# A change to a kernel

A Trainium2 kernel in raw Bass. Each change is traced through the code before it is run; then its result is given, and at the end why.

## The inputs

From the reference program:

~~~python
D_MODEL = 1024
BATCH = 1
SEQ = 256
DEPTH = 1
PLE_DIM = 256
EPS = 1e-6
GLA_HEADS = 4
GLA_DK = 128
GLA_DV = 256
GLA_QK_W = GLA_HEADS * GLA_DK
GLA_V_W = GLA_HEADS * GLA_DV
GLA_RANK = 16
GLA_TAU = 16.0
GLA_CHUNK = 64
ATT_GROUPS = ((128, 1), (512, 4), (2048, 16))
ATT_HEADS_PER_GROUP = 4
ATT_HEAD_DIM = 64
ATT_HEADS = ATT_HEADS_PER_GROUP * len(ATT_GROUPS)
ATT_W = ATT_HEADS * ATT_HEAD_DIM
ATT_OUT_W = ATT_HEADS_PER_GROUP * ATT_HEAD_DIM
ROT_DIM = ATT_HEAD_DIM // 4
ROPE_THETA = 500000.0
N_EXPERTS = 32
TOP_K = 4
D_EXPERT = D_MODEL
SWIGLU_ALPHA = 1.702
SWIGLU_LIMIT = 7.0
IN_SPLITS = (GLA_QK_W, GLA_QK_W, GLA_V_W, GLA_V_W, 2 * GLA_RANK, ATT_W, ATT_W, ATT_W, D_MODEL, D_MODEL)
IN_COLS = sum(IN_SPLITS)
kernel_name = 'hybrid_gla_dilated_moe_encoder'
_drawn_inputs = setup_inputs
def setup_inputs(seed: int = 0) -> dict:
    key = jax.random.key(seed)
    ks = jax.random.split(key, 24)
    f32 = jnp.float32
    nrm = lambda kk, shape, scale: jax.random.normal(kk, shape, f32) * scale
    gain = lambda kk, shape: 1.0 + 0.02 * jax.random.normal(kk, shape, f32)
    return {
        'x': nrm(ks[0], (BATCH, SEQ, D_MODEL), 1.0),
        'p': nrm(ks[1], (DEPTH, BATCH, SEQ, PLE_DIM), 1.0),
        'positions': jnp.tile(jnp.arange(SEQ, dtype=jnp.int32)[None, :], (BATCH, 1)),
        'norm_mix': gain(ks[2], (DEPTH, D_MODEL)),
        'w_in': nrm(ks[3], (DEPTH, D_MODEL, IN_COLS), D_MODEL ** -0.5),
        'gla_fgate_up': nrm(ks[4], (DEPTH, 2, GLA_RANK, GLA_QK_W), GLA_RANK ** -0.5),
        'gla_fgate_bias': nrm(ks[5], (DEPTH, 2, GLA_QK_W), 0.1),
        'gla_out_norm': gain(ks[6], (DEPTH, GLA_HEADS, GLA_DV)),
        'w_branch_gla': nrm(ks[7], (DEPTH, GLA_V_W, D_MODEL), GLA_V_W ** -0.5),
        'w_branch_attn': nrm(ks[8], (DEPTH, ATT_OUT_W, D_MODEL), ATT_OUT_W ** -0.5),
        'w_out': nrm(ks[9], (DEPTH, D_MODEL, D_MODEL), D_MODEL ** -0.5),
        'norm_ffn': gain(ks[10], (DEPTH, D_MODEL)),
        'router_w': nrm(ks[11], (DEPTH, D_MODEL, N_EXPERTS), D_MODEL ** -0.5),
        'router_b': nrm(ks[12], (DEPTH, N_EXPERTS), 0.01),
        'expert_w1': nrm(ks[13], (DEPTH, N_EXPERTS, D_MODEL, 2 * D_EXPERT), D_MODEL ** -0.5),
        'expert_b1': nrm(ks[14], (DEPTH, N_EXPERTS, 2 * D_EXPERT), 0.01),
        'expert_w2': nrm(ks[15], (DEPTH, N_EXPERTS, D_EXPERT, D_MODEL), D_EXPERT ** -0.5),
        'expert_b2': nrm(ks[16], (DEPTH, N_EXPERTS, D_MODEL), 0.01),
        'norm_ple': gain(ks[17], (DEPTH, D_MODEL)),
        'ple_gate_w': nrm(ks[18], (DEPTH, D_MODEL, D_MODEL), D_MODEL ** -0.5),
        'ple_proj': nrm(ks[19], (DEPTH, PLE_DIM, D_MODEL), PLE_DIM ** -0.5),
        'norm_final': gain(ks[20], (D_MODEL,)),
    }
def setup_inputs(seed=0):
    import zlib
    import numpy as np
    out = dict(_drawn_inputs(seed))
    spreads = {}
    factors = {'gla_out_norm': 3.437,
     'expert_b1': 8.0,
     'expert_b2': 8.0,
     'norm_ple': 152.118,
     'norm_final': 25.695}
    for name, (base, spread) in spreads.items():
        noise = np.random.default_rng([zlib.crc32(name.encode()), seed]).standard_normal(out[name].shape)
        drawn = base * np.exp(spread * noise) if base else spread * noise
        out[name] = jnp.asarray(drawn.astype(out[name].dtype))
    for name, factor in factors.items():
        out[name] = (out[name] * factor).astype(out[name].dtype)
    return out
~~~

## The kernel

This version passes the check below. Parts that the changes do not touch are left out, as marked.

~~~python
from contextlib import ExitStack
import math
import numpy as np
import concourse.bass as bass
from concourse import mybir
F32 = mybir.dt.float32
BF16 = mybir.dt.bfloat16
I32 = mybir.dt.int32
U32 = mybir.dt.uint32
ALU = mybir.AluOpType
ACT = mybir.ActivationFunctionType
AX = mybir.AxisListType.X
P = 128
D = 1024
SEQ = 256
NT = SEQ // P
KC = D // P
EPS = 1e-6
BANK = 512
GH, DK, DV = 4, 128, 256
RANK = 16
TAU = 16.0
CH = 64
NCH = SEQ // CH
AH, HD, GROUPS = 4, 64, 3
# ... lines 26 to 32 left out
NE, TOPK = 32, 4
# ... lines 34 to 38 left out
C_Q, C_K = 0, GH * DK
C_V = C_K + GH * DK
C_R = C_V + GH * DV
C_LOW = C_R + GH * DV
# ... lines 43 to 46 left out
SLABS = [(C_LOW, 2 * RANK, True), (C_Q, 512, True), (C_K, 512, True), (C_V, 512, False), (C_V + 512, 512, False),
         (C_QA, 512, False), (C_QA + 512, 512, False), (C_QA + 1024, 512, False),
         (C_VA, 512, False), (C_VA + 512, AW - 512, False), (C_R, 512, False), (C_R + 512, 512, False),
         (C_GA, 512, True), (C_GA + 512, 512, True), (C_GB, 512, True), (C_GB + 512, 512, True)]
# ... lines 51 to 54 left out
def build(nc, x, p, positions, norm_mix, w_in, fgate_up, fgate_bias, out_norm, w_gla, w_att, w_out, norm_ffn,
          router_w, router_b, w1, b1, w2, b2, norm_ple, ple_gate_w, ple_proj, norm_final, out):
    with ExitStack() as ctx:
        def sb(name, shape, dt=F32):
            return ctx.enter_context(nc.sbuf_tensor(name, shape, dt))
        def sem(name):
            return ctx.enter_context(nc.semaphore(name))
        RING = sb("RING", [P, WSLOTS, 2048])
        ringf = RING[:, :, :].rearrange("p s n -> p (s n)")
        AREA = sb("AREA", [P, 96 * 256])
        def at(kib, n):
            return AREA[:, kib * 256:kib * 256 + n]
# ... lines 67 to 70 left out
        W_A = slot(0, KC * D).rearrange("p (k n) -> p k n", k=KC)
# ... lines 72 to 92 left out
        X = at(0, 2048).rearrange("p (t d) -> p t d", t=NT)
        H = at(8, 2048).rearrange("p (t d) -> p t d", t=NT)
        HT = at(16, 2048).rearrange("p (k s) -> p k s", k=KC)
        QK_T = at(24, 2048)
        YT = at(24, 2048).rearrange("p (k s) -> p k s", k=KC)
        V = at(32, 2048).rearrange("p (t d) -> p t d", t=NT)
        R = at(40, 2048).rearrange("p (t d) -> p t d", t=NT)
        GA = at(48, 2048).rearrange("p (k s) -> p k s", k=KC)
        GB = at(56, 2048).rearrange("p (k s) -> p k s", k=KC)
        QKA = at(64, 3072).rearrange("p (t f) -> p t f", t=NT)
        VA = at(76, 1536).rearrange("p (t f) -> p t f", t=NT)
        AM = at(82, 1536).bitcast(I32).rearrange("p (t j) -> p t j", t=NT)
        W_B = at(88, 2048).rearrange("p (k n) -> p k n", k=2)
# ... lines 106 to 124 stand in the diff
        TRI = sb("TRI", [P, P])
        MF = sb("MF", [P, CH])
        MB = sb("MB", [P, CH])
        IOS = sb("IOS", [P, CAP])
        IO32 = sb("IO32", [P, NE])
        UB = sb("UB", [NE, D])
        VEC = slot(6, P)[0:40, :]
        COL = sb("COL", [P, 40])
        RW = sb("RW", [P, KC, NE])
        RB = sb("RB", [1, NE])
# ... lines 135 to 137 left out
        SS = sb("SS", [P, 16])
        POSI = sb("POSI", [P, NT], I32)
# ... lines 140 to 145 left out
        MX = sb("MX", [P, 4 * 8])
        LOG = sb("LOG", [P, NT, NE])
        TOP = sb("TOP", [P, NT, 8])
        TOPI = sb("TOPI", [P, NT, 8], U32)
        TOPF = sb("TOPF", [P, NT, 8])
        TW = sb("TW", [P, NT, 8])
        GATES = sb("GATES", [P, NT, NE])
        SEL = sb("SEL", [P, NT, NE])
        RANKS = sb("RANKS", [P, NT, NE])
        GATT = sb("GATT", [NE, SEQ])
        CNT = sb("CNT", [P, 1])
# ... lines 157 to 160 left out
        PS = ctx.enter_context(nc.psum_tensor("PS", [P, 8, BANK], F32))
        def bank(i, n=BANK, base=0):
            return PS[:, i, base:base + n]
# ... lines 164 to 173 stand in the diff
        vec_turned, cols_ready = sem("vec_turned"), sem("cols_ready")
        slab_done, slab_act, slab_dve, sil = sem("slab_done"), sem("slab_emptied_act"), sem("slab_emptied_dve"), sem("r_sigmoid")
        z_done, z_read, z_abs, lse_part, g_cum = sem("z_done"), sem("z_read"), sem("z_abs"), sem("z_log"), sem("g_cum")
        diff, expd, expd_used = sem("gla_diff"), sem("gla_exp"), sem("gla_exp_used")
        qt_ready, kst_ready, scores_done, st_ready = sem("qt_ready"), sem("kst_ready"), sem("gla_scores"), sem("st_ready")
        kst_turned, kstok_ready, kv_done, state_ready = sem("kst_turned"), sem("kstok_ready"), sem("kv_done"), sem("state_ready")
        o_done, o_sq, y_ready = sem("o_done"), sem("o_squares"), sem("y_ready")
        ang_ready, trig, rotated = sem("ang_ready"), sem("trig_ready"), sem("rotated")
        qka_turned, qkat_ready = sem("qka_turned"), sem("qkat_ready")
        att_s, att_masked, att_max, att_exp, att_prob = (sem(n) for n in ("att_scores", "att_masked", "att_max", "att_exp", "att_prob"))
        att_t, pt_ready, att_o, yat_ready = sem("att_turned"), sem("pt_ready"), sem("att_out"), sem("yat_ready")
        a_done, a_used, b_done, m_ready = sem("branch_a_done"), sem("branch_a_used"), sem("branch_b_done"), sem("merged")
        mix_done, x_mixed = sem("mix_done"), sem("x_mixed")
        p_turned, ptt_ready, pp_done, pp_ready = sem("p_turned"), sem("ptt_ready"), sem("pp_done"), sem("pp_ready")
        log_done, log_read, logits_max, top_exp = sem("log_done"), sem("log_read"), sem("top_ready"), sem("top_exp")
        sel_ready, rank_done, gatt_done, gatt_ready, b2_done = (sem(n) for n in ("sel_ready", "rank_done", "gatt_done", "gatt_ready", "b2_done"))
        flag_ready, b1p_ready, b2_added = sem("flag_ready"), sem("b1p_ready"), sem("b2_added")
        land = [sem(f"w_land{s}") for s in range(WSLOTS)]
        w_used = sem("w_used")
        onehot, gd_ready, tg_done, gt_ready = sem("onehot_ready"), sem("gd_ready"), sem("gd_turned"), sem("gt_ready")
        ga_done, ht_ready, hid_done, gate_in = sem("gathered"), sem("hte_ready"), sem("hid_done"), sem("gate_ready")
# ... lines 195 to 201 stand in the diff
                count[s.name] = count.get(s.name, 0) + 1
                ins.then_inc(s, 1)
                eng.wait_ge(s, count[s.name])
# ... lines 205 to 214 left out
                    body(q)
            eng.nop()
# ... lines 217 to 257 stand in the diff
                        eng.dma_start(RING[:, s, :], w1[0, e, s * P:(s + 1) * P, :]).then_inc(land[s], 16)
                    else:
                        eng.dma_start(RING[:, s, :].rearrange("p (a n) -> p a n", a=2),
                                      w2[0, e, (s - 8) * 2 * P:(s - 7) * 2 * P, :].rearrange("(a p) n -> p a n", p=P)
                                      ).then_inc(land[s], 16)
# ... lines 263 to 269 stand in the diff
                with eng.Fori(first, NE) as e:
                    for s in range(WSLOTS):
                        n = q * NE + e
# ... lines 273 to 276 left out
                        else:
# ... lines 278 to 288 stand in the diff
            step(eng.memset(UB[:, :], 0.0), u_zero)
            step(eng.memset(IDENT[:, :], 0.0))
# ... lines 291 to 298 left out
            for h in range(2):
                rows = slice(CH * h, CH * h + CH)
                step(eng.affine_select(out=MF[rows, :], in_=MF[rows, :], compare_op=ALU.is_ge, fill=0.0, base=0,
                                       pattern=[[1, CH]], channel_multiplier=-1))
                step(eng.affine_select(out=MB[rows, :], in_=MB[rows, :], compare_op=ALU.is_gt, fill=0.0, base=0,
                                       pattern=[[-1, CH]], channel_multiplier=1))
            step(eng.iota(IOS[:, :], pattern=[[1, CAP]], base=0, channel_multiplier=0, allow_small_or_imprecise_dtypes=True))
# ... lines 306 to 322 stand in the diff
                eng.wait_ge(slab_done, i + 1)
# ... lines 324 to 328 left out
            eng.wait_ge(z_done, 1)
            for c in range(8):
                ins = act(G_B0[:, c * SEQ:(c + 1) * SEQ], bank(4 + c // 2, SEQ, c % 2 * SEQ), ACT.Identity,
                          bias=COL[:, 32 + c:33 + c])
# ... lines 333 to 364 left out
            for t in range(NT):
                for h in range(GH):
                    step(act(YJUNK[:, 0:DV], PS[:, 4 + 2 * t + h // 2, h % 2 * DV:h % 2 * DV + DV], ACT.Square,
                             accum_out=SS[:, 4 + GH * t + h:5 + GH * t + h]), o_sq)
            eng.wait_ge(inv_ready, 2)
# ... lines 370 to 372 left out
            for n in range(6):
                eng.wait_ge(qka_turned, n + 1)
                step(act(QKAT[:, 2 * n:2 * n + 2, :].rearrange("p c s -> p (c s)"), bank(4 + n % 4), ACT.Copy), qkat_ready)
            def gates_a(i):
                b = slab_banks(i)
                dst = (GA, GA, GB, GB)[i - 12][:, 4 * (i % 2):4 * (i % 2) + 4, :]
                step(act(dst.rearrange("p k s -> p (k s)"), pair(b), ACT.Sigmoid), slab_act)
            def soft(h):
                for t in range(NT):
# ... lines 382 to 385 left out
                    step(act(PROB[t], SCO[t], ACT.Exp, scale=HD ** -0.5, bias=MX[:, 8 + u:9 + u],
                             accum_out=MX[:, 16 + u:17 + u]), att_exp)
# ... lines 388 to 403 left out
            soft(3)
# ... lines 405 to 420 stand in the diff
                act(SIG, GATE, ACT.Sigmoid, scale=ALPHA).then_inc(sig_ready, 1)
            def a_copy(n):
                eng.wait_ge(at_done, n)
                past(eng, oe_done, n - 1)
                act(AT, bank(5), ACT.Copy).then_inc(at_ready, 1)
            def out_copy(n):
                eng.wait_ge(oe_done, n)
                past(eng, sc_done, 2 * n - 2)
                act(OUTE, bank(4), ACT.Copy).then_inc(oe_ready, 1)
            def moe(q):
                def one(i):
# ... lines 432 to 435 left out
                    act(GT.rearrange("p e t s -> p (e t s)"), bank(4), ACT.Copy).then_inc(gt_ready, 1)
# ... lines 437 to 443 left out
                    one(i)
# ... lines 445 to 456 stand in the diff
            tt, ts, stt = eng.tensor_tensor, eng.tensor_scalar, eng.scalar_tensor_tensor
            def invert(s, n):
                step(ts(s, s, 1.0 / n, EPS, ALU.mult, ALU.add))
                step(eng.reciprocal(s, s), inv_ready)
                inverted[0] += 1
                eng.wait_ge(rms_ready, inverted[0])
# ... lines 463 to 467 left out
            def turn_copy(use, dst, col):
                for j in range(4):
                    eng.wait_ge(turned, 4 * use + j + 1)
                    step(tt(dst[:, 2 * j:2 * j + 2, :], bank(4 + j).rearrange("p (c s) -> p c s", c=2),
                            COL[:, col + 2 * j:col + 2 * j + 2].unsqueeze(2).broadcast_to([P, 2, SEQ]), ALU.mult), turn_read)
# ... lines 473 to 479 stand in the diff
            step(eng.tensor_copy(COL[:, :], bank(7, 40)), cols_ready)
            turn_copy(0, HT, 0)
            eng.wait_ge(slab_done, 1)
            step(eng.tensor_copy(LOWT[:, :], PS[0:2 * RANK, 0, 0:SEQ]), slab_dve)
            eng.wait_ge(pos_in, 16)
# ... lines 485 to 515 left out
            step(stt(out=G_B0, in0=G_B0, scalar=0.0, in1=G_B1, op0=ALU.min, op1=ALU.subtract))
            half = GH * SEQ
# ... lines 518 to 523 stand in the diff
            two = lambda v: v.rearrange("p (d f) -> p d f", d=2)
            def difference(refs, sign):
                for d in range(2):
                    b = chunks(G_B1, d)
                    ref = b[:, :, refs[d]:refs[d] + 1].broadcast_to([P, GH * NCH, CH])
                    x0, x1 = (b, ref) if sign > 0 else (ref, b)
# ... lines 530 to 553 stand in the diff
            for t in range(NT):
                t1, t2 = heads[:, t, :, 0:HALF], heads[:, t, :, HALF:ROT]
                cos, sin = (CS[:, v, t * HALF:(t + 1) * HALF].unsqueeze(1).broadcast_to([P, 2 * AHEADS, HALF]) for v in range(2))
# ... lines 557 to 616 left out
            def ya_copy(h):
                eng.wait_ge(att_o, h + 1)
                rows = slice(HD * (h % 2), HD * (h % 2) + HD)
                step(eng.tensor_copy(YAT[rows, h // 2, :], PS[rows, 6, 0:SEQ]), yat_ready)
            def branch_a(j):
                eng.wait_ge(a_done, j + 1)
# ... lines 623 to 637 left out
            for n in range(4):
                t, c = n // 2, n % 2
                eng.wait_ge(mix_done, n + 1)
                xv = X[:, t, c * 512:c * 512 + 512]
                step(tt(xv, xv, bank(4 + n), ALU.add), x_mixed)
            eng.wait_ge(squares, 4)
# ... lines 644 to 669 stand in the diff
            step(tt(rk, rk, SEL[:, :, :].rearrange("p t e -> p (t e)"), ALU.mult))
# ... lines 671 to 678 stand in the diff
            def step1(ins):
# ... lines 680 to 687 left out
            def gathered(j, n):
                eng.wait_ge(ga_done, n)
                eng.tensor_copy(SELE[:, :, :], SELT[:, bass.ds(2 * j, 2)].unsqueeze(2).broadcast_to([P, 2, CAP])
                                ).then_inc(sele_ready, 1)
                tt(HTE, pair(2).rearrange("p (k s) -> p k s", k=KC),
                   COL[:, 8:16].unsqueeze(2).broadcast_to([P, KC, 2 * CAP]), ALU.mult).then_inc(ht_ready, 1)
            def swiglu(n):
# ... lines 695 to 697 left out
                ts(UP, hid[:, :, 1], LIMIT, -LIMIT, ALU.min, ALU.max).then_inc(hid_read, 1)
                eng.wait_ge(hid_read, n)
                stt(out=UP, in0=UP, scalar=1.0, in1=GATE, op0=ALU.add, op1=ALU.mult).then_inc(glu_part, 1)
# ... lines 701 to 703 left out
                tt(A, UP, SIG, ALU.mult).then_inc(a_ready, 1)
            def add_x(n, t):
                eng.wait_ge(sc_done, 2 * n - 1 + t)
                tt(X[:, t, :], X[:, t, :], pair(6), ALU.add).then_inc(x_added, 1)
            def moe(q):
                first = q * PAIRS
                if not isinstance(q, int):
                    ts(IOS[:, :], IOS[:, :], float(CAP), None, ALU.add).then_inc(ios_moved, 1)
                    eng.wait_ge(ios_moved, q)
                    eng.wait_ge(tg_done, first)
                    eng.wait_ge(gd_ready, first)
# ... lines 715 to 720 stand in the diff
                        eng.wait_ge(ga_done, m + 1)
# ... lines 722 to 734 left out
                one(0, False)
# ... lines 736 to 772 stand in the diff
            eng.wait_ge(iotas, 1)
            eng.wait_ge(vec_in, 80)
            eng.transpose(bank(7, 40), VEC[:, :], IDENT[0:40, 0:40]).then_inc(vec_turned, 1)
# ... lines 776 to 785 left out
            def slab(i):
                c0, w, by_feature = SLABS[i]
                eng.wait_ge(slab_in[i % 2], 16 * (i // 2 + 1))
                if i >= 2:
                    mine, n = emptied(i - 2)
                    eng.wait_ge(slab_dve if mine else slab_act, n)
                wv = SLAB[i % 2]
                if by_feature:
                    for c in range(-(-w // P)):
                        m = min(P, w - c * P)
                        for k in range(KC):
                            ins = mm(PS[0:m, 2 * (i % 2) + c // 2, c % 2 * SEQ:c % 2 * SEQ + SEQ], wv[:, k, c * P:c * P + m],
                                     HT[:, k, :], start=k == 0, stop=k == KC - 1)
                else:
                    for t in range(NT):
                        for k in range(KC):
                            ins = mm(bank(2 * (i % 2) + t, w), HT[:, k, t * P:(t + 1) * P], wv[:, k, 0:w],
                                     start=k == 0, stop=k == KC - 1)
                ins.then_inc(slab_done, 1)
# ... lines 805 to 807 left out
            eng.wait_ge(u_in, 32)
# ... lines 809 to 816 left out
            for d in range(2):
                for h in range(GH):
                    for c in range(NCH):
                        f = (d * GH + h) * SEQ + c * CH
                        rows = slice(c % 2 * CH, c % 2 * CH + CH)
# ... lines 822 to 834 left out
            eng.wait_ge(slab_dve, 3)
            eng.wait_ge(st_ready, 2)
            eng.wait_ge(kstok_ready, 4)
            for s in range(NCH - 1):
                for dh in range(DH):
                    d, h = dh // GH, dh % GH
                    c = s if d == 0 else NCH - 1 - s
                    rows = slice(c % 2 * CH, c % 2 * CH + CH)
# ... lines 843 to 850 left out
            for c in range(NCH):
                t, rows = c // 2, slice(c % 2 * CH, c % 2 * CH + CH)
                for h in range(GH):
# ... lines 854 to 857 left out
                    if c < NCH - 1:
                        f = (GH + h) * SEQ + c * CH
                        parts.append((QIN[:, f:f + CH], STATE[8 * (NCH - 2 - c) + GH + h]))
                    for n, (l, r) in enumerate(parts):
# ... lines 862 to 870 stand in the diff
                if n >= 4:
# ... lines 872 to 876 left out
                ins.then_inc(qka_turned, 1)
            def scores(h):
                rows = slice(HD * (h % 2), HD * (h % 2) + HD)
# ... lines 880 to 897 left out
            def head_out(h):
                eng.wait_ge(pt_ready, NT * h + NT)
                if h == 0:
                    eng.wait_ge(slab_dve, 5)
                rows = slice(HD * (h % 2), HD * (h % 2) + HD)
# ... lines 903 to 911 left out
            def branch_a(j):
                if j % 2 == 0:
                    eng.wait_ge(slab_act, emptied(14 + j // 2)[1])
                if j == 0:
                    eng.wait_ge(wa_in, 16)
# ... lines 917 to 941 left out
            eng.wait_ge(m_ready, 4)
            eng.wait_ge(wout_in, 16)
            for n in range(4):
                t, c = n // 2, n % 2
# ... lines 946 to 966 stand in the diff
                for k in range(KC):
# ... lines 968 to 974 stand in the diff
                if t:
                    mm(o, ONES[:, :], SEL[:, 0, :], start=False, stop=True)
# ... lines 977 to 992 stand in the diff
                for k in range(KC):
                    for t in range(NT):
                        ins = mm(PS[:, 2 + k // 4, k % 4 * P:k % 4 * P + P], H[:, t, k * P:(k + 1) * P],
# ... lines 996 to 1028 left out
            def scatter(n, e, t):
                eng.wait_ge(oe_ready, n)
                past(eng, x_added, 2 * n - 2 + t)
                for h in range(2):
                    ins = mm(bank(6 + h), GT[CAP * h:CAP * h + CAP, e, t, :], OUTE[CAP * h:CAP * h + CAP, :], start=True, stop=True)
                ins.then_inc(sc_done, 1)
# ... lines 1035 to 1040 stand in the diff
                    eng.wait_ge(ht_ready, m + 1)
# ... lines 1042 to 1047 stand in the diff
                    ins.then_inc(tg_done, 1)
                    if not last:
# ... lines 1050 to 1061 left out
                one(0, False)
                with eng.Fori(1, PAIRS - 1) as i:
# ... lines 1064 to 1069 stand in the diff
            eng.wait_ge(wg_in, 16)
# ... lines 1071 to 1077 stand in the diff
        "norm_ple", "ple_gate_w", "ple_proj", "norm_final"]
def kernel(**inputs):
# ... lines 1080 to 1093 left out
~~~

## The check

Each version is built for the chip and then run in the instruction-level simulator with its race detector on. The run must end, and the outputs must be finite and agree with the reference within bounds. A version can fail by a data race, a semaphore race, a deadlock, NaN or inf, wrong values, a read of memory that it has not written, or a refusal by the build. The simulator fills memory that was never written with NaN and refuses most reads of bytes that still belong to an earlier tile.

## Change 1, to the kernel above

~~~diff
--- before.py
+++ after.py
@@ -106,19 +106,19 @@
         ROTB = [at(8 + 2 * i, 384).rearrange("p (t h j) -> p t h j", t=NT, j=HALF) for i in range(4)]
         JUNK = at(16, 2048)
         YJUNK = at(8, 2048)
-        PP = at(24, 2048).rearrange("p (t d) -> p t d", t=NT)
         W_G = at(32, KC * D).rearrange("p (k n) -> p k n", k=KC)
-        B1S = at(56, 2048)
+        B1S = at(8, 2048)
         B1P = at(64, 1024).bitcast(BF16)
         HTE = at(68, 1024).rearrange("p (k s) -> p k s", k=KC)
         GT = at(72, 512).rearrange("p (e t s) -> p e t s", e=2, t=NT)
         GD = at(74, 512).rearrange("p (e t f) -> p e t f", e=2, t=NT)
         GATE, SIG, UP = at(76, 512), at(78, 512), at(80, 512)
+        HITS = at(76, NT * TOPK * NE)
         A, AT, OUTE = at(82, 512), at(84, 512), at(86, 512)
-        PTOK = at(82, 512).rearrange("p (t d) -> p t d", t=NT)
-        PTT = at(84, 512).rearrange("p (k s) -> p k s", k=2)
-        W_P = at(88, 2048).rearrange("p (k n) -> p k n", k=2)
-        NF = at(88, 1024)
+        PTOK = at(88, 512).rearrange("p (t d) -> p t d", t=NT)
+        PTT = at(90, 512).rearrange("p (k s) -> p k s", k=2)
+        W_P = at(24, 2048).rearrange("p (k n) -> p k n", k=2)
+        NF = at(92, 1024)
         ONEHOT = sb("ONEHOT", [P, NT, 2, CAP])
         IDENT = sb("IDENT", [P, P])
         ONES = sb("ONES", [P, P])
@@ -164,10 +164,11 @@
         def pair(i):
             return PS[:, i:i + 2, :].rearrange("p b n -> p (b n)")
         dve_step, act_step, pool_step = sem("dve_step"), sem("act_step"), sem("pool_step")
-        x_in, vec_in, small_in, pos_in = sem("x_in"), sem("vec_in"), sem("small_in"), sem("pos_in")
+        x_in = [sem("x_in0"), sem("x_in1")]
+        vec_in, small_in, pos_in = sem("vec_in"), sem("small_in"), sem("pos_in")
         slab_in = [sem("slab_in0"), sem("slab_in1")]
         wa_in, wb_in, wout_in, p_in, b1_in, b2_in = (sem(n) for n in ("wa_in", "wb_in", "wout_in", "p_in", "b1_in", "b2_in"))
-        wg_in, nf_in, u_in, out_done_dma = sem("wg_in"), sem("nf_in"), sem("u_in"), sem("out_written")
+        wg_in, nf_in, u_in, out_written = sem("wg_in"), sem("nf_in"), sem("u_in"), sem("out_written")
         u_zero, consts, iotas = sem("u_zero"), sem("consts"), sem("iotas")
         squares, h_ready, turned, turn_read = sem("squares"), sem("h_ready"), sem("turned"), sem("turn_read")
         inv_ready, rms_ready = sem("inverse_ready"), sem("rms_ready")
@@ -195,7 +196,7 @@
         hid_read, glu_part, sig_ready, a_ready = sem("hid_read"), sem("glu_part"), sem("sig_ready"), sem("a_ready")
         at_done, at_ready, oe_done, oe_ready = sem("a_turned"), sem("at_ready"), sem("expert_out"), sem("oute_ready")
         sc_done, x_added, pleg_done, ple_sig = sem("scattered"), sem("x_added"), sem("ple_gate_done"), sem("ple_sig")
-        fin_ready, x_final, sele_ready, ios_moved = sem("fin_ready"), sem("x_final"), sem("sele_ready"), sem("ios_moved")
+        gates_ready, fin_ready, x_final, sele_ready, ios_moved = sem("gates_ready"), sem("fin_ready"), sem("x_final"), sem("sele_ready"), sem("ios_moved")
         def steps(eng, own):
             count = {}
             def step(ins, s=own):
@@ -217,41 +218,34 @@
         block = ctx.enter_context(nc.Block())
         @block.sync
         def _(eng):
-            eng.dma_start(X, x[0].rearrange("(t p) d -> p t d", p=P)).then_inc(x_in, 16)
+            for t in range(NT):
+                eng.dma_start(X[:, t, :], x[0, t * P:(t + 1) * P, :]).then_inc(x_in[t], 16)
             def load_slab(i):
                 c0, w, _ = SLABS[i]
                 if i >= 2:
                     eng.wait_ge(slab_done, i - 1)
                 eng.dma_start(SLAB[i % 2][:, :, 0:w], w_in[0, :, c0:c0 + w].rearrange("(k p) n -> p k n", p=P)
                               ).then_inc(slab_in[i % 2], 16)
-            load_slab(0)
-            load_slab(1)
-            for i, v in enumerate((norm_mix[0], norm_ffn[0], norm_ple[0], out_norm[0].rearrange("a b -> (a b)"),
-                                   fgate_bias[0].rearrange("a b -> (a b)"))):
-                eng.dma_start(VEC[8 * i:8 * i + 8, :], v.rearrange("(k p) -> k p", p=P)).then_inc(vec_in, 16)
-            with nc.allow_non_contiguous_dma(reason="256 positions"):
-                eng.dma_start(POSI[:, :], positions[0].rearrange("(t p) -> p t", p=P)).then_inc(pos_in, 16)
-            eng.wait_ge(u_zero, 1)
-            for d in range(2):
-                eng.dma_start(UB[RANK * d:RANK * d + RANK, 512 * d:512 * d + 512], fgate_up[0, d]).then_inc(u_in, 16)
-            eng.dma_start(RW[:, :, :], router_w[0].rearrange("(k p) n -> p k n", p=P)).then_inc(small_in, 16)
-            eng.dma_start(RB[:, :], router_b).then_inc(small_in, 16)
+            for i in range(12):
+                load_slab(i)
             eng.dma_start(W_B, w_att[0].rearrange("(k p) n -> p k n", p=P)).then_inc(wb_in, 16)
-            for i in range(2, len(SLABS)):
+            eng.wait_ge(z_done, 1)
+            eng.dma_start(UB[:, :], b2[0]).then_inc(b2_in, 16)
+            load_slab(12)
+            eng.wait_ge(o_sq, 2 * GH)
+            for r in range(3):
+                eng.dma_start(B1S[32 * r:32 * r + 32, :], b1[0]).then_inc(b1_in, 16)
+            eng.wait_ge(y_ready, 8)
+            eng.dma_start(W_A, w_gla[0].rearrange("(k p) n -> p k n", p=P)).then_inc(wa_in, 16)
+            for i in range(13, len(SLABS)):
                 load_slab(i)
-                if i == 12:
-                    eng.wait_ge(y_ready, 8)
-                    eng.dma_start(W_A, w_gla[0].rearrange("(k p) n -> p k n", p=P)).then_inc(wa_in, 16)
             eng.wait_ge(slab_done, len(SLABS))
             eng.dma_start(W_OUT, w_out[0].rearrange("(k p) n -> p k n", p=P)).then_inc(wout_in, 16)
-            eng.wait_ge(z_done, 1)
-            eng.dma_start(UB[:, :], b2[0]).then_inc(b2_in, 16)
+            eng.wait_ge(a_done, 4)
+            eng.dma_start(W_P, ple_proj[0].rearrange("(k p) n -> p k n", p=P)).then_inc(p_in, 16)
             eng.wait_ge(b_done, 4)
-            eng.dma_start(W_P, ple_proj[0].rearrange("(k p) n -> p k n", p=P)).then_inc(p_in, 16)
             eng.dma_start(PTOK, p[0, 0].rearrange("(t p) d -> p t d", p=P)).then_inc(p_in, 16)
-            eng.wait_ge(m_ready, 4)
-            for r in range(3):
-                eng.dma_start(B1S[32 * r:32 * r + 32, :], b1[0]).then_inc(b1_in, 16)
+            eng.dma_start(NF, norm_final.rearrange("(a n) -> a n", a=1).to_broadcast([P, D])).then_inc(nf_in, 16)
             def load_expert(e, slots):
                 for s in slots:
                     if s < 8:
@@ -263,7 +257,6 @@
             load_expert(0, range(0, 8))
             eng.wait_ge(mix_done, 4)
             load_expert(0, range(8, WSLOTS))
-            eng.wait_ge(b1p_ready, 3)
             eng.dma_start(W_G, ple_gate_w[0].rearrange("(k p) n -> p k n", p=P)).then_inc(wg_in, 16)
             def experts(q):
                 first = 1 if isinstance(q, int) else 0
@@ -278,11 +271,10 @@
                             eng.wait_ge(w_used, (n - 1) * (WSLOTS - 2) + (s + 1 if s < 7 else s))
                         load_expert(e, [s])
             runtime_pass(eng, experts)
-            eng.wait_ge(pp_ready, 1)
-            eng.dma_start(NF, norm_final.rearrange("(a n) -> a n", a=1).to_broadcast([P, D])).then_inc(nf_in, 16)
-            eng.wait_ge(fin_ready, 1)
-            eng.dma_start(out[0].rearrange("(t p) d -> p t d", p=P), X).then_inc(out_done_dma, 16)
-            eng.wait_ge(out_done_dma, 16)
+            for t in range(NT):
+                eng.wait_ge(fin_ready, t + 1)
+                eng.dma_start(out[0, t * P:(t + 1) * P, :], X[:, t, :]).then_inc(out_written, 16)
+            eng.wait_ge(out_written, 16 * NT)
         @block.gpsimd
         def _(eng):
             step = steps(eng, pool_step)
@@ -306,17 +298,37 @@
             step(eng.iota(IO32[:, :], pattern=[[1, NE]], base=0, channel_multiplier=0, allow_small_or_imprecise_dtypes=True))
             step(eng.iota(IOT, pattern=[[-P, NT], [1, SEQ]], base=0, channel_multiplier=-1))
             step(eng.iota(SELI[:, 0, :], pattern=[[-1, NE]], base=NE, channel_multiplier=1), iotas)
+            eng.wait_ge(b1_in, 48)
+            eng.wait_ge(qka_turned, 6)
+            step(eng.memset(B1P, 0.0))
+            for r in range(3):
+                rows = slice(32 * r, 32 * r + 32)
+                for part in range(r + 1):
+                    step(eng.tensor_copy(B1P[rows, :], B1S[rows, :]), b1p_ready if part == r else pool_step)
+                    if part < r:
+                        step(eng.tensor_tensor(B1S[rows, :], B1S[rows, :], B1P[rows, :], ALU.subtract))
         @block.scalar
         def _(eng):
             step = steps(eng, act_step)
             act = eng.activation
             def sum_squares(col, junk, n):
                 for t in range(NT):
+                    if n == 1:
+                        eng.wait_ge(x_in[t], 16)
                     step(act(junk[:, t * D:(t + 1) * D], X[:, t, :], ACT.Square, accum_out=SS[:, col + t:col + t + 1]), squares)
                 eng.wait_ge(inv_ready, n)
                 step(act(SS[:, col:col + NT], SS[:, col:col + NT], ACT.Sqrt), rms_ready)
-            eng.wait_ge(x_in, 16)
+            for i, v in enumerate((norm_mix[0], norm_ffn[0], norm_ple[0], out_norm[0].rearrange("a b -> (a b)"),
+                                   fgate_bias[0].rearrange("a b -> (a b)"))):
+                eng.dma_start(VEC[8 * i:8 * i + 8, :], v.rearrange("(k p) -> k p", p=P)).then_inc(vec_in, 16)
             sum_squares(0, JUNK, 1)
+            with nc.allow_non_contiguous_dma(reason="256 positions"):
+                eng.dma_start(POSI[:, :], positions[0].rearrange("(t p) -> p t", p=P)).then_inc(pos_in, 16)
+            eng.wait_ge(u_zero, 1)
+            for d in range(2):
+                eng.dma_start(UB[RANK * d:RANK * d + RANK, 512 * d:512 * d + 512], fgate_up[0, d]).then_inc(u_in, 16)
+            eng.dma_start(RW[:, :, :], router_w[0].rearrange("(k p) n -> p k n", p=P)).then_inc(small_in, 16)
+            eng.dma_start(RB[:, :], router_b).then_inc(small_in, 16)
             eng.wait_ge(ang_ready, 1)
             step(act(CS[:, :, :], ANG[:, :, :], ACT.Sin), trig)
             def slab_banks(i):
@@ -405,16 +417,12 @@
             pt_copy(3)
             eng.wait_ge(x_mixed, 4)
             sum_squares(2, JUNK, 3)
+            eng.wait_ge(logits_max, 1)
+            for t in range(NT):
+                ins = act(TW[:, t, 0:TOPK], TOP[:, t, 0:TOPK], ACT.Exp, bias=MX[:, t:t + 1], accum_out=MX[:, 2 + t:3 + t])
+            step(ins, top_exp)
             eng.wait_ge(p_turned, 1)
             step(act(PTT.rearrange("p k s -> p (k s)"), bank(0), ACT.Copy), ptt_ready)
-            eng.wait_ge(pp_done, 1)
-            for t in range(NT):
-                ins = act(PP[:, t, :], pair(2 * t), ACT.Copy)
-            step(ins, pp_ready)
-            eng.wait_ge(logits_max, 1)
-            for t in range(NT):
-                ins = act(TW[:, t, 0:TOPK], TOP[:, t, 0:TOPK], ACT.Exp, bias=MX[:, t:t + 1], accum_out=MX[:, 2 + t:3 + t])
-            step(ins, top_exp)
             def sigmoid(n):
                 eng.wait_ge(gate_in, n)
                 past(eng, a_ready, n - 1)
@@ -445,12 +453,15 @@
             runtime_pass(eng, moe)
             eng.wait_ge(x_final, 1)
             sum_squares(12, YJUNK, 4)
-            for n in range(4):
-                t, c = n // 2, n % 2
-                eng.wait_ge(pleg_done, n + 1)
-                step(act(H[:, t, c * 512:c * 512 + 512], bank(n), ACT.Sigmoid), ple_sig)
-            eng.wait_ge(x_final, 2)
-            sum_squares(14, YJUNK, 5)
+            for t in range(NT):
+                for c in range(2):
+                    n = 2 * t + c
+                    eng.wait_ge(pleg_done, n + 1)
+                    step(act(H[:, t, c * 512:c * 512 + 512], bank(4 + n), ACT.Sigmoid), ple_sig)
+                eng.wait_ge(x_final, 2 + t)
+                step(act(H[:, t, :], X[:, t, :], ACT.Square, accum_out=SS[:, 14 + t:15 + t]), squares)
+                eng.wait_ge(inv_ready, 5 + t)
+                step(act(SS[:, 14 + t:15 + t], SS[:, 14 + t:15 + t], ACT.Sqrt), rms_ready)
         @block.vector
         def _(eng):
             step = steps(eng, dve_step)
@@ -473,7 +484,8 @@
             for j in range(HALF):
                 ins = eng.memset(INVF[:, j:j + 1], float(np.float32(THETA) ** np.float32(-2.0 * j / ROT)))
             step(ins)
-            eng.wait_ge(x_in, 16)
+            for t in range(NT):
+                eng.wait_ge(x_in[t], 16)
             eng.wait_ge(squares, 2)
             normed(0)
             eng.wait_ge(vec_turned, 1)
@@ -518,6 +530,12 @@
             step(eng.tensor_tensor_scan(G_B1[:, 0:half], RESET, G_B0[:, 0:half], 0.0, ALU.mult, ALU.add))
             step(eng.tensor_tensor_scan(G_B1[:, 2 * half - 1:half - 1:-1], RESET, G_B0[:, 2 * half - 1:half - 1:-1],
                                         0.0, ALU.mult, ALU.add), g_cum)
+            def empty_to(i, dst):
+                eng.wait_ge(slab_done, i + 1)
+                w = SLABS[i][1]
+                for t in range(NT):
+                    ins = eng.tensor_copy(dst[:, t, :], bank(2 * (i % 2) + t, w))
+                step(ins, slab_dve)
             chunks = lambda v, d: v[:, d * half:(d + 1) * half].rearrange("p (c i) -> p c i", i=CH)
             q2 = QK_T[:, 0:half].unsqueeze(1).broadcast_to([P, 2, half])
             k2 = QK_T[:, half:2 * half].unsqueeze(1).broadcast_to([P, 2, half])
@@ -530,24 +548,18 @@
                     ins = tt(chunks(G_D, d), x0, x1, ALU.subtract)
                 step(ins, diff)
             difference((CH // 2 - 1, CH // 2), 1)
+            empty_to(3, V[:, :, 0:512])
             eng.wait_ge(slab_act, 2)
             eng.wait_ge(expd, 1)
             step(tt(two(QT_), two(G_E), q2, ALU.mult), expd_used)
             eng.wait_ge(expd, 2)
             step(tt(two(KT_), two(G_B0), k2, ALU.mult), qt_ready)
             difference((CH - 1, 0), -1)
+            empty_to(4, V[:, :, 512:1024])
             eng.wait_ge(expd, 3)
             step(tt(two(QIN), two(G_E), q2, ALU.mult), expd_used)
             eng.wait_ge(expd, 4)
             step(tt(two(KST), two(G_B0), k2, ALU.mult), kst_ready)
-            def empty_to(i, dst):
-                eng.wait_ge(slab_done, i + 1)
-                w = SLABS[i][1]
-                for t in range(NT):
-                    ins = eng.tensor_copy(dst[:, t, :], bank(2 * (i % 2) + t, w))
-                step(ins, slab_dve)
-            empty_to(3, V[:, :, 0:512])
-            empty_to(4, V[:, :, 512:1024])
             eng.wait_ge(trig, 1)
             eng.wait_ge(slab_act, 5)
             heads = QKA.rearrange("p t (h e) -> p t h e", e=HD)
@@ -644,26 +656,22 @@
             normed(2)
             turn_copy(2, HT, 8)
             eng.wait_ge(log_done, 1)
-            step(eng.tensor_copy(LOG[:, :, :].rearrange("p t e -> p (t e)"), bank(0, NT * NE)))
+            step(eng.tensor_copy(LOG[:, :, :].rearrange("p t e -> p (t e)"), bank(0, NT * NE)), log_read)
             for t in range(NT):
                 step(eng.max(TOP[:, t, :], LOG[:, t, :]))
                 step(eng.max_index(TOPI[:, t, :], TOP[:, t, :], LOG[:, t, :]))
             step(eng.tensor_copy(TOPF[:, :, :], TOPI[:, :, :]))
             step(ts(MX[:, 0:NT], TOP[:, :, 0], -1.0, None, ALU.mult), logits_max)
+            four = [P, NT, TOPK, NE]
+            hit = HITS.rearrange("p (t k e) -> p t k e", t=NT, k=TOPK)
+            step(tt(hit, IO32[:, :].unsqueeze(1).unsqueeze(1).broadcast_to(four),
+                    TOPF[:, :, 0:TOPK].unsqueeze(3).broadcast_to(four), ALU.is_equal))
+            step(eng.reduce_sum(SEL[:, :, :], HITS.rearrange("p (t k e) -> p t e k", t=NT, k=TOPK), AX), sel_ready)
             eng.wait_ge(top_exp, 1)
             step(eng.reciprocal(MX[:, 4:4 + NT], MX[:, 2:2 + NT]))
-            for t in range(NT):
-                step(ts(TW[:, t, 0:TOPK], TW[:, t, 0:TOPK], MX[:, 4 + t:5 + t], None, ALU.mult))
-                for k in range(TOPK):
-                    idx, w = TOPF[:, t, k:k + 1], TW[:, t, k:k + 1]
-                    if k == 0:
-                        step(ts(GATES[:, t, :], IO32[:, :], idx, w, ALU.is_equal, ALU.mult))
-                        step(ts(SEL[:, t, :], IO32[:, :], idx, None, ALU.is_equal))
-                    else:
-                        step(ts(RANKS[:, t, :], IO32[:, :], idx, w, ALU.is_equal, ALU.mult))
-                        step(tt(GATES[:, t, :], GATES[:, t, :], RANKS[:, t, :], ALU.add))
-                        step(stt(out=SEL[:, t, :], in0=IO32[:, :], scalar=idx, in1=SEL[:, t, :], op0=ALU.is_equal, op1=ALU.add),
-                             sel_ready if k == TOPK - 1 else dve_step)
+            step(tt(TW[:, :, 0:TOPK], TW[:, :, 0:TOPK], MX[:, 4:4 + NT].unsqueeze(2).broadcast_to([P, NT, TOPK]), ALU.mult))
+            step(tt(hit, hit, TW[:, :, 0:TOPK].unsqueeze(3).broadcast_to(four), ALU.mult))
+            step(eng.reduce_sum(GATES[:, :, :], HITS.rearrange("p (t k e) -> p t e k", t=NT, k=TOPK), AX), gates_ready)
             eng.wait_ge(rank_done, 1)
             rk = RANKS[:, :, :].rearrange("p t e -> p (t e)")
             step(ts(rk, bank(1, NT * NE), 1.0, None, ALU.add))
@@ -671,8 +679,6 @@
             step(ts(rk, rk, -1.0, None, ALU.add))
             step(eng.reduce_max(CNT[:, :], bank(1, NE, NT * NE), AX))
             step(eng.tensor_copy(CNTI[:, :], CNT[:, :]), flag_ready)
-            eng.wait_ge(gatt_done, 1)
-            step(eng.tensor_copy(GATT[:, :], PS[0:NE, 2, 0:SEQ]), gatt_ready)
             def choose(j):
                 step1(tt(ONEHOT[:, :, :, :], IOS[:, :].unsqueeze(1).unsqueeze(1).broadcast_to([P, NT, 2, CAP]),
                          RANKS[:, :, bass.ds(2 * j, 2)].unsqueeze(3).broadcast_to([P, NT, 2, CAP]), ALU.is_equal))
@@ -715,6 +721,14 @@
                 choose(0)
                 weigh(0, first + 1)
                 gathered(0, first + 1)
+                if isinstance(q, int):
+                    eng.wait_ge(gatt_done, 1)
+                    step(eng.tensor_copy(GATT[:, :], PS[0:NE, 0, 0:SEQ]), gatt_ready)
+                    for n in range(4):
+                        t, c = n // 2, n % 2
+                        eng.wait_ge(b2_done, n + 1)
+                        xv = X[:, t, c * 512:c * 512 + 512]
+                        step(tt(xv, xv, bank(4 + n), ALU.add), b2_added)
                 def one(i, last):
                     m = first + i
                     if not last:
@@ -736,37 +750,22 @@
                 with eng.Fori(1, PAIRS - 1) as i:
                     one(i, False)
                 one(PAIRS - 1, True)
-            eng.wait_ge(b1_in, 48)
-            step(eng.memset(B1P, 0.0))
-            for r in range(3):
-                rows = slice(32 * r, 32 * r + 32)
-                for part in range(r + 1):
-                    step(eng.tensor_copy(B1P[rows, :], B1S[rows, :]), b1p_ready if part == r else dve_step)
-                    if part < r:
-                        step(tt(B1S[rows, :], B1S[rows, :], B1P[rows, :], ALU.subtract))
-            for n in range(4):
-                t, c = n // 2, n % 2
-                eng.wait_ge(b2_done, n + 1)
-                xv = X[:, t, c * 512:c * 512 + 512]
-                step(tt(xv, xv, bank(4 + n), ALU.add), b2_added)
             runtime_pass(eng, moe)
             step(eng.memset(CNT[:, :], 0.0), x_final)
             eng.wait_ge(squares, 6)
             normed(12)
             turn_copy(3, HT, 16)
-            for n in range(4):
-                t, c = n // 2, n % 2
-                cols = slice(c * 512, c * 512 + 512)
-                eng.wait_ge(ple_sig, n + 1)
-                step(tt(H[:, t, cols], H[:, t, cols], PP[:, t, cols], ALU.mult))
-                step(tt(X[:, t, cols], X[:, t, cols], H[:, t, cols], ALU.add))
-            step(eng.memset(CNT[:, :], 0.0), x_final)
-            eng.wait_ge(squares, 8)
             eng.wait_ge(nf_in, 16)
-            invert(SS[:, 14:14 + NT], D)
-            for t in range(NT):
-                ins = stt(out=X[:, t, :], in0=X[:, t, :], scalar=SS[:, 14 + t:15 + t], in1=NF, op0=ALU.mult, op1=ALU.mult)
-            ins.then_inc(fin_ready, 1)
+            for t in range(NT):
+                for c in range(2):
+                    n = 2 * t + c
+                    cols = slice(c * 512, c * 512 + 512)
+                    eng.wait_ge(ple_sig, n + 1)
+                    step(tt(H[:, t, cols], H[:, t, cols], bank(n), ALU.mult))
+                    step(tt(X[:, t, cols], X[:, t, cols], H[:, t, cols], ALU.add), x_final if c else dve_step)
+                eng.wait_ge(squares, 7 + t)
+                invert(SS[:, 14 + t:15 + t], D)
+                step(stt(out=X[:, t, :], in0=X[:, t, :], scalar=SS[:, 14 + t:15 + t], in1=NF, op0=ALU.mult, op1=ALU.mult), fin_ready)
         @block.tensor
         def _(eng):
             mm = eng.matmul
@@ -862,9 +861,9 @@
                         ins = mm(o, l, r, start=n == 0, stop=n == len(parts) - 1)
             ins.then_inc(o_done, 1)
             slab(11)
+            slab(12)
             eng.wait_ge(y_ready, 8)
             turn(1, R)
-            slab(12)
             eng.wait_ge(rotated, 2)
             eng.wait_ge(turn_read, 8)
             for n in range(6):
@@ -946,21 +945,9 @@
                 for k in range(KC):
                     ins = mm(bank(4 + n), GA[:, k, t * P:(t + 1) * P], W_OUT[:, k, c * 512:c * 512 + 512], start=k == 0, stop=k == KC - 1)
                 ins.then_inc(mix_done, 1)
-            eng.wait_ge(p_in, 32)
-            for c in range(2):
-                for t in range(NT):
-                    ins = eng.transpose(bank(0, P, c * SEQ + t * P), PTOK[:, t, c * P:(c + 1) * P], IDENT[:, :])
-            ins.then_inc(p_turned, 1)
-            eng.wait_ge(ptt_ready, 1)
-            for t in range(NT):
-                for c in range(2):
-                    for k in range(2):
-                        ins = mm(bank(2 * t + c), PTT[:, k, t * P:(t + 1) * P], W_P[:, k, c * 512:c * 512 + 512], start=k == 0, stop=k == 1)
-            ins.then_inc(pp_done, 1)
             eng.wait_ge(h_ready, 4)
             turn(2, H)
             eng.wait_ge(turn_read, 12)
-            eng.wait_ge(pp_ready, 1)
             eng.wait_ge(small_in, 32)
             for t in range(NT):
                 o = bank(0, NE, t * NE)
@@ -968,7 +955,13 @@
                     mm(o, HT[:, k, t * P:(t + 1) * P], RW[:, k, :], start=k == 0, stop=False)
                 ins = mm(o, ONES[0:1, :], RB[:, :], start=False, stop=True)
             ins.then_inc(log_done, 1)
-            eng.wait_ge(sel_ready, NT)
+            eng.wait_ge(p_in, 32)
+            eng.wait_ge(log_read, 1)
+            for c in range(2):
+                for t in range(NT):
+                    ins = eng.transpose(bank(0, P, c * SEQ + t * P), PTOK[:, t, c * P:(c + 1) * P], IDENT[:, :])
+            ins.then_inc(p_turned, 1)
+            eng.wait_ge(sel_ready, 1)
             for t in range(NT):
                 o = bank(1, NE, t * NE)
                 mm(o, TRI[:, :], SEL[:, t, :], start=True, stop=t == 0)
@@ -977,16 +970,6 @@
             for t in range(NT):
                 ins = mm(bank(1, NE, NT * NE), ONES[:, :], SEL[:, t, :], start=t == 0, stop=t == NT - 1)
             ins.then_inc(rank_done, 1)
-            for t in range(NT):
-                ins = eng.transpose(PS[0:NE, 2, t * P:(t + 1) * P], GATES[:, t, :], IDENT[:, :])
-            ins.then_inc(gatt_done, 1)
-            eng.wait_ge(gatt_ready, 1)
-            eng.wait_ge(b2_in, 16)
-            for n in range(4):
-                t, c = n // 2, n % 2
-                mm(bank(4 + n), GATT[:, t * P:(t + 1) * P], UB[:, c * 512:c * 512 + 512], start=True, stop=True).then_inc(b2_done, 1)
-            eng.wait_ge(b1p_ready, 3)
-            eng.wait_ge(b2_added, 4)
             def gather(n):
                 eng.wait_ge(onehot, n)
                 past(eng, ht_ready, n - 1)
@@ -1035,6 +1018,19 @@
             def moe(q):
                 first = q * PAIRS
                 gather(first + 1)
+                if isinstance(q, int):
+                    eng.wait_ge(gates_ready, 1)
+                    for t in range(NT):
+                        ins = eng.transpose(PS[0:NE, 0, t * P:(t + 1) * P], GATES[:, t, :], IDENT[:, :])
+                    ins.then_inc(gatt_done, 1)
+                    eng.wait_ge(gatt_ready, 1)
+                    eng.wait_ge(b2_in, 16)
+                    for n in range(4):
+                        t, c = n // 2, n % 2
+                        mm(bank(4 + n), GATT[:, t * P:(t + 1) * P], UB[:, c * 512:c * 512 + 512], start=True, stop=True
+                           ).then_inc(b2_done, 1)
+                    eng.wait_ge(b1p_ready, 3)
+                    eng.wait_ge(ptt_ready, 1)
                 def one(i, last):
                     m = first + i
                     n = 2 * m
@@ -1042,6 +1038,8 @@
                     hidden(n + 1, 0)
                     eng.wait_ge(gd_ready, m + 1)
                     past(eng, oe_ready, n)
+                    if isinstance(m, int):
+                        eng.wait_ge(b2_added, 4)
                     for e in range(2):
                         for t in range(NT):
                             ins = eng.transpose(bank(4, P, (2 * e + t) * P), GD[:, e, t, :], IDENT[:, :])
@@ -1064,6 +1062,11 @@
                     one(i, False)
                 one(PAIRS - 1, True)
             runtime_pass(eng, moe)
+            eng.wait_ge(p_in, 32)
+            for t in range(NT):
+                for c in range(2):
+                    for k in range(2):
+                        mm(bank(2 * t + c), PTT[:, k, t * P:(t + 1) * P], W_P[:, k, c * 512:c * 512 + 512], start=k == 0, stop=k == 1)
             eng.wait_ge(h_ready, 6)
             turn(3, H)
             eng.wait_ge(turn_read, 16)
@@ -1071,7 +1074,7 @@
             for n in range(4):
                 t, c = n // 2, n % 2
                 for k in range(KC):
-                    ins = mm(bank(n), HT[:, k, t * P:(t + 1) * P], W_G[:, k, c * 512:c * 512 + 512], start=k == 0, stop=k == KC - 1)
+                    ins = mm(bank(4 + n), HT[:, k, t * P:(t + 1) * P], W_G[:, k, c * 512:c * 512 + 512], start=k == 0, stop=k == KC - 1)
                 ins.then_inc(pleg_done, 1)
 _INS = ["x", "p", "positions", "norm_mix", "w_in", "gla_fgate_up", "gla_fgate_bias", "gla_out_norm", "w_branch_gla",
         "w_branch_attn", "w_out", "norm_ffn", "router_w", "router_b", "expert_w1", "expert_b1", "expert_w2", "expert_b2",
~~~

### Trace

1. Hunks in diff order.
- Buffers: `PP` goes. `B1S` moves from 56 to 8 KiB, `PTOK`/`PTT` to 88/90, `W_P` to 24, `NF` to 92, and `HITS` is new at 76.
- Semaphores: `x_in` becomes two, `out_done_dma` is renamed, `gates_ready` is added.
- Sync queue: x in halves, small loads moved to ACT, `b2` and `b1` loads earlier, waits `b1p_ready` and `pp_ready` dropped, output in halves.
- GpSimd: now builds `B1P` from `B1S`.
- ACT: issues small DMAs, `top_exp` ahead of the `PTT` copy, final part per t.
- DVE: `empty_to(3)`/`(4)` earlier, gates by `HITS`, `GATT` and b2 additions inside `moe`, `B1P` work removed, per-t ending.
- PE: slab 12 before `y_ready`, p transposes after the router, gate transposes into bank 0 inside `moe`, PLE projection into banks 0-3 at the end, gate product in banks 4-7.

2. Startup loads. x half t raises `x_in[t]` by 16. ACT waits for each half when `n == 1`, and DVE waits for both. `vec_in` reaches 80 from five ACT DMAs issued before `sum_squares(0, ...)`. The `positions` load follows that call, which waits on `inv_ready` 1. DVE gives that in `normed(0)`, ahead of its `pos_in` wait, so no cycle forms. `u_in` reaches 32 and `small_in` 32, as waited for.

3. Sync queue, slabs 0 to 11, 12, then 13 to 15. `load_slab(2)` waits for `slab_done` 1, and `load_slab(11)` for 10. Next comes `z_done` 1 for `UB`: the z products have read the old `UB` by then. `load_slab(12)` needs `slab_done` 11, then `o_sq` 8 is needed. On PE, `o_done` precedes `slab(11)`, and ACT's squares follow `o_done`. Then `y_ready` 8 precedes `W_A`, as before. Slab 12's product uses banks 0-1 and the `turn` uses 4-7. The printed lines show no cycle; slab 10's emptying lines are left out.

4. `empty_to(3)` now stands before `expd_used`, and `empty_to(4)` after `qt_ready`. Could PE hold slab 3 behind `qt_ready`? The deciding PE lines, 809-816 and 822-834, are left out, so this stays undetermined. The slab banks 2-3 and 0-1 and the target `V` at 32 are unchanged.

5. `W_P` at 24-32 covers `YT`. The load waits for `a_done` 4, the last branch-a product that reads `YT`. `PTOK` (88-90) and `NF` (92-96) cover `W_B`, whose readers end at `b_done` 4. `PTT` (90-92) is written by ACT after `p_turned`, which follows `p_in` 32. `HITS` is 2·4·32 = 256 floats, 76-77 KiB, over `VA` (dead after attention) and `GATE`, which DVE writes later, behind its own waits in `step`. These moves hold.

6. `B1S` at 8-16 KiB is exactly `H` (`H = at(8, 2048)`), on partitions 0-95. Before the load: `YJUNK` is there until `o_sq` 8, which the queue waits for. `ROTB` also lies there, and the old `YJUNK` use already had to follow the readers of `ROTB`'s first buffer or collide with them. GpSimd then waits for `b1_in` 48 and `qka_turned` 6. `B1P` at 64-68 lies on `QKA`, whose last PE reads are counted by `qka_turned` 6. The start of the sequence is guarded.

7. What guards its end? GpSimd reads `B1S` three times for r = 2, with writes `step(eng.tensor_tensor(B1S[rows, :], B1S[rows, :], B1P[rows, :], ALU.subtract))` between. The next writer of 8-16 KiB is DVE's `normed(2)`, filling `H` for `turn(2, H)`. Ahead of it stand `eng.wait_ge(mix_done, n + 1)` and `eng.wait_ge(squares, 4)`. Neither comes from GpSimd.

8. Could an indirect route exist? The only signals on GpSimd's reads of `B1S` are `b1p_ready` and `pool_step`. `b1p_ready` 3 is awaited by PE inside `moe`, after `gather`, which depends on the router and so on `normed(2)`: too late. Sync's old wait on it is removed. Could a left-out line await it earlier? In the earlier version DVE raised `b1p_ready` after `flag_ready`, later than `normed(2)`; an unchanged wait on any path into `normed(2)` would have hung that version. An unchanged wait on a higher `pool_step` count would have hung likewise. So no such line exists. GpSimd and DVE are independent engines ordered only through semaphores, as the Trainium skill states on its architecture page. The shared SBUF port decides contention, not this order. GpSimd's `B1S` accesses and DVE's `H` writes are unordered on the same bytes: a data race.

9. PSUM bank 0 in the router part. Logits go to bank 0; DVE copies them and raises `log_read`; PE waits for it before the p transposes. ACT does `top_exp`, then after `p_turned` reads `bank(0)` into `PTT` and raises `ptt_ready`. PE meanwhile proceeds through `rank_done` (bank 1), `gather(1)` (banks 2-3), then `eng.wait_ge(gates_ready, 1)` and transposes `GATES` into `PS[0:NE, 0, ...]`.

10. Does `gates_ready` cover the `PTT` read? DVE reaches it through `top_exp` 1, which ACT signals before the `PTT` copy. The first `onehot` is raised by DVE, after `rank_done`. The printed `eng.wait_ge(ptt_ready, 1)` stands after the four b2 products. So PE's write to bank 0, partitions 0-31, and ACT's read of all of bank 0 have nothing between them. The Trainium skill's PSUM page says two engines on one bank and quadrant collide, which adds a second race of the same class. In time ACT's short copy likely ends early, but no wait says so.

11. Remaining `moe` prologue. DVE copies `GATT` after `gatt_done`; PE waits `gatt_ready` and `b2_in`. Products go to banks 4-7, one per n; `b2_added` 4 is awaited before the gate transposes use bank 4. Bank 5's `AT` and banks 6-7's scatter come later on PE. This closes.

12. Ending. PLE products fill banks 0-3 and stay there; `turn(3, H)` uses 4-7, and so does the gate product, behind `turn_read` 16. Counts: `x_final` 1, 2, 3; `squares` 6, 7, 8; `inv_ready` 4, 5, 6 matching `inverted`. ACT reuses `H[:, t, :]` as junk only after `x_final` 2 + t, following DVE's read. `out_written` 32 matches two stores. `HITS` views have one partition and three free dimensions, and GpSimd touches SBUF only.

13. Forecast: the earliest certain missing order is `B1S` on GpSimd against `H` in DVE's `normed(2)`, with the bank 0 pair after it. Numbers would probably come out right by timing, yet a detector that asks for an ordering should report a data race.

Verdict before the run: it fails with a data race (chance of passing: 14 in 100).

### Result

The version failed with a data race.

~~~text
RaceCondition: Single-core race (core 0)
WRITE(AREA) without proper synchronization with prior op READ(AREA) which is Pool instruction #23, but this WRITE is only synchronized with Pool instructions through #21.
Prior Instruction I-391 :  PL TensorCopy wait:S[pool_step]>=15 out=[dt.bfloat16@AREA_set+32768:[[49152, 32], [1, 2048]]] in=[dt.float32@AREA_set+2048:[[24576, 32], [1, 2048]]]  update:S[b1p_ready]++1
Current Instruction I-1283 : DVE TensorScalarPtr wait:S[rms_ready]>=3 out=[dt.float32@AREA_set+2048:[[24576, 128], [1, 1024]]] in=[dt.float32@AREA_set:[[24576, 128], [1, 1024]], dt.float32@SS_set+2:[[16, 128], [1, 1]]] op0=AluOpType.mult reverse0=False op1=AluOpType.bypass reverse1=False apply_transpose=False is_tensor_scalar_addr=False is_scalar_tensor_tensor=False is_tensor_tensor_scan=False negate_second_output=False  update:S[h_ready]++1
~~~

## Trying a fix

Steps 7 and 8 found it: Pool #23, I-391, reads `B1S` at float offset 2048 of `AREA`; DVE I-1283 writes `H` there, ordered only through Pool #21. A `b1p_ready` wait before `normed(2)` is missing. Steps 9 and 10's bank 0 slip is mended too.

~~~diff
--- before.py
+++ after.py
@@ -654,4 +654,5 @@
                 step(tt(xv, xv, bank(4 + n), ALU.add), x_mixed)
             eng.wait_ge(squares, 4)
+            eng.wait_ge(b1p_ready, 3)
             normed(2)
             turn_copy(2, HT, 8)
@@ -1020,4 +1021,5 @@
                 gather(first + 1)
                 if isinstance(q, int):
+                    eng.wait_ge(ptt_ready, 1)
                     eng.wait_ge(gates_ready, 1)
                     for t in range(NT):
@@ -1031,5 +1033,4 @@
                            ).then_inc(b2_done, 1)
                     eng.wait_ge(b1p_ready, 3)
-                    eng.wait_ge(ptt_ready, 1)
                 def one(i, last):
                     m = first + i
~~~

`b1p_ready` 3 rises on the last copy that reads `B1S`, after every Pool access to it, so `H` is written later. Pool needs only `b1_in` 48 and `qka_turned` 6, both due before `normed(2)`, so no cycle forms. `ptt_ready` 1 depends on `top_exp` and `p_turned`, not on the gate transposes. The risk is a further race in the later, unreached part; its printed counts agree, so passing is likely. Chance of passing: 82 in 100.

The patched version passed the check.

The run confirms both waits together; the bank 0 hunk had no run of its own, so its need rests on the printed lines, and the patched version was not run on a chip. The order added is the one missing. `normed(2)` can no longer overlap GpSimd's `B1P` work, nor the gate transposes ACT's `PTT` copy. A separate place for `B1S` would keep the first overlap.

## Why change 1 failed

The deciding rule, that engines are ordered only by semaphores, is in the Trainium skill's architecture page, and the check applies it. In the kernel before the change `B1S` lay at 56 KiB, off the bytes of `H`, so the two needed no order between them; DVE also did this work itself, after `normed(2)`. A chip has the same gap: a late GpSimd would read normalised x as expert biases.

The trace in hindsight. The forecast was right. Step 7 decided it, and step 8 ruled out an unseen route by what an unchanged wait would have done to the earlier kernel; the message and the passing run bear both out.

False, in step 7: "reads `B1S` three times for r = 2". Three copies and two subtracts read it, so five instructions do.

Step 10's bank 0 pair is also unordered in the printed code. The first run stopped without reporting it. The patched version orders it: `eng.wait_ge(ptt_ready, 1)` stands before the gate transposes.

Step 4 rested on left-out lines. Steps 2, 5 and 6 partly did, for `normed`, the readers of `YT` and the earlier users of 8 KiB.

To carry over. When a buffer moves onto another's bytes, or its work moves to another engine, find what makes the next writer of those bytes follow the last access to the buffer, as well as what guards the first write. Work that moves off an engine loses that engine's program order.
